# Two-layer hybrid attention transformer trunk with split-precision matmuls

A Trainium2 kernel in Tile, and a series of changes to it. Each change is traced through the code, then its result is given.

The kernel runs two transformer layers over 1024 tokens: a mixer of attention rows, an output projection, a feed-forward block and layer norms. Operands of most matmuls are split by ScalarE and VectorE (for weights also GpSimd) into a high and a low part, and `mm3` adds three TensorE products in PSUM. In the mixers, `stream` interleaves attention rows of five stages with generators that project the next group's tiles; `down` builds its output from block products in two sets of four PSUM tiles and feeds finished rows to `ln_pipe`. Tiles of one tag share the slots of their pool (30 for `g`), and scratch arrays in HBM are tiles too. The framework derives the waits that the data needs from the recorded reads and writes of each tile.

## The inputs

The reference program's inputs, by name, type and shape:

~~~text
x: float32 [1, 1024, 1024]
ab_w_in: float32 [1, 1024, 1440]
ab_q_norm: float32 [1, 384]
ab_w_uq: float32 [1, 384, 768]
ab_kv_norm: float32 [1, 256]
ab_w_ukv: float32 [1, 256, 1024]
ab_sinks: float32 [1, 8]
ab_w_out: float32 [1, 1024, 1024]
cd_w_in: float32 [1, 1024, 3080]
cd_b_forget: float32 [1, 8]
cd_rel_bias: float32 [1, 320, 8]
cd_w_out: float32 [1, 1024, 1024]
ln1_g: float32 [2, 1024]
ln1_b: float32 [2, 1024]
ffn_w_gate: float32 [2, 1024, 2816]
ffn_w_up: float32 [2, 1024, 2816]
ffn_w_down: float32 [2, 2816, 1024]
ln2_g: float32 [2, 1024]
ln2_b: float32 [2, 1024]
~~~

## The kernel

This version passes the check below. Parts that the changes do not touch are left out, as marked.

~~~python
import math
from contextlib import ExitStack
import numpy as np
import concourse.bass as bass
import concourse.tile as tile
from concourse import mybir
from concourse.masks import make_identity
from concourse._compat import with_exitstack
F32 = mybir.dt.float32
F32R = mybir.dt.float32r
AF = mybir.ActivationFunctionType
ALU = mybir.AluOpType
PSUM = bass.MemoryType.PSUM
DRAM = bass.MemoryType.DRAM
S = 1024
D = 1024
P = 128
KT = D // P
TT = S // P
HD = 64
FF = 2816
NF = FF // P
ALPHA = 4.0 ** 0.25
LN_EPS = 1e-5
RMS_EPS = 1e-6
NEG = -1e30
WC = 512
CFG = dict(gp=30, wrp=3, whp=6, sp=3, hp=6, bp=2, tp=11, pd=3, ps=2, pt=2, pv=1)
def fv(ap):
    return ap.bitcast(F32)
class Core:
    def __init__(self, ctx, tc):
        self.nc = nc = tc.nc
        self.tc = tc
        pool = lambda name, bufs, **kw: ctx.enter_context(tc.tile_pool(name=name, bufs=bufs, **kw))
        self.cp = pool("cp", 1)
        self.gp = pool("gp", CFG["gp"])
        self.wrp = pool("wrp", CFG["wrp"])
        self.whp = pool("whp", CFG["whp"])
        self.sp = pool("sp", CFG["sp"])
        self.hp = pool("hp", CFG["hp"])
        self.bp = pool("bp", CFG["bp"])
        self.tp = pool("tp", CFG["tp"])
        self.mp = pool("mp", 4)
        self.stp = pool("stp", 2)
        self.dp = pool("dp", 1, space=DRAM)
        self.pd = pool("pd", CFG["pd"], space=PSUM)
        self.ps = pool("ps", CFG["ps"], space=PSUM)
        self.pt = pool("pt", CFG["pt"], space=PSUM)
        self.pv = pool("pv", CFG["pv"], space=PSUM)
        self.n = 0
        self.wpool = True
        self.bank = 0
        self.ident = self.cp.tile([P, P], F32, name="ident")
        make_identity(nc, self.ident)
        self.mhalf = self.cp.tile([P, 1], F32, name="mhalf")
        nc.gpsimd.memset(self.mhalf, -0.5)
# ... lines 58 to 60 left out
    def g(self, dt=F32R):
        return self.gp.tile([P, 1024], dt, tag="g", name=self.nm("g"))
    def h(self, dt=F32R):
        return self.hp.tile([P, 1024], dt, tag="h", name=self.nm("h"))
    def w(self):
        return self.whp.tile([P, 2, WC], F32R, tag="wh", name=self.nm("wh"))
    def wflat(self):
        return self.w().rearrange("p l c -> p (l c)")
    def s(self):
        return self.sp.tile([P, 1024], F32, tag="s", name=self.nm("s"))
    def t(self):
        return self.tp.tile([P, 512], F32, tag="t", name=self.nm("t"))
    def b(self):
        return self.bp.tile([P, 1024], F32, tag="b", name=self.nm("b"))
    def m(self, w=1, tag="m"):
        return self.mp.tile([P, 8], F32, tag=tag, name=self.nm("m"))[:, 0:w]
    def psd(self):
        return self.pd.tile([P, 512], F32, tag="d", name=self.nm("pd"))
    def pss(self):
        return self.ps.tile([P, 512], F32, tag="s", name=self.nm("ps"))
    def pst(self):
        return self.pt.tile([P, 512], F32, tag="t", name=self.nm("pt"))
    def psv(self):
        return self.pv.tile([P, 512], F32, tag="v", name=self.nm("pv"))
    def split(self, hi, lo, src):
        self.nc.scalar.copy(hi, src)
        self.nc.vector.tensor_tensor(lo, src, fv(hi), op=ALU.subtract)
    def weight(self, src, cols, hl=None):
        raw = self.wrp.tile([P, WC], F32, tag="wr", name=self.nm("wr"))[:, 0:cols]
        if hl is None:
            hl = self.w()
        hl = hl[:, :, 0:cols]
        self.nc.sync.dma_start(raw, src)
        if self.wpool:
            self.nc.scalar.copy(hl[:, 0, :], raw)
            self.nc.gpsimd.tensor_tensor(hl[:, 1, :], raw, fv(hl[:, 0, :]), op=ALU.subtract)
        else:
            self.split(hl[:, 0, :], hl[:, 1, :], raw)
        return hl
    def ftile(self, src, tile=lambda: None):
        return [self.weight(src[i], 512, tile()) for i in range(2)]
    def mm3(self, out, stat, mov, first, last, more=False):
        for i, (a, c) in enumerate(((0, 0), (0, 1), (1, 0))):
            self.nc.tensor.matmul(out, stat[a], mov[c], start=first and i == 0, stop=last and i == 2, skip_group_check=more)
    def fproj(self, ws, xt, half):
        out = self.psd()
        for k in range(KT):
# ... lines 108 to 110 left out
        return out
    def load_row_bcast(self, ap):
        t = self.b()
        self.nc.sync.dma_start(t, ap.partition_broadcast(P))
        return t
# ... lines 116 to 121 left out
    def ln_stats(self, y):
        nc = self.nc
        st = self.stp.tile([P, 2, 6], F32, tag="st", name=self.nm("st"))
# ... lines 125 to 129 left out
    def ln_turn(self, y, xt, tt):
        nc = self.nc
        for q in range(2):
# ... lines 133 to 137 left out
            for k in range(2):
                hi, lo = (x[q * 2 + k][tt // 4][:, :, o] for x in xt)
                self.split(hi, lo, p[:, k * 256 : k * 256 + 256].rearrange("p (k c) -> p k c", k=2))
    def ln_pipe(self, y, g, b, turn, done, short=(), sums=None):
        st = {}
        nc = self.nc
        def stats(i):
            if sums is None:
                mv, r = self.ln_stats(y[i])
                return mv[:, 0:1], -1.0, r
            ns = self.m(1, "ns")
            nc.vector.tensor_scalar(ns, sums[i][:, 0:1], sums[i][:, 1:2], -1.0 / D, op0=ALU.add, op1=ALU.mult)
            sq = self.m(1, "sq")
            nc.scalar.activation(self.h(F32), y[i], AF.Square, bias=ns, accum_out=sq)
            r = self.m()
            nc.gpsimd.tensor_scalar(r, sq, 1.0 / D, LN_EPS, op0=ALU.mult, op1=ALU.add)
            r2 = self.m(1, "r2")
            nc.gpsimd.tensor_tensor(r2, r, self.mhalf, op=ALU.pow)
            return ns, 1.0, r2
        def push(i):
            if 0 <= i - 1 < TT and i - 1 not in short:
                yt = y[i - 1]
                mean, sign, r = st[i - 1]
                nm = self.m(1, "nm")
                nc.vector.scalar_tensor_tensor(nm, mean, sign, r, op0=ALU.mult, op1=ALU.mult)
                nc.scalar.activation(yt, yt, AF.Identity, bias=nm, scale=r)
                nc.vector.tensor_tensor(yt, yt, g, op=ALU.mult)
            if i < TT:
                st[i] = stats(i)
            if i in short:
                yt = y[i]
                mean, sign, r = st[i]
                for op, s, row in ((ALU.subtract if sign < 0 else ALU.add, mean, g), (ALU.mult, r, b)):
                    for o in (slice(0, 512), slice(512, D)):
                        nc.vector.scalar_tensor_tensor(yt[:, o], yt[:, o], s, row[:, o], op0=op,
                                                       op1=ALU.mult if row is g else ALU.add)
                        if row is b:
                            done(i, yt[:, o], o)
            z = i - 2
            if 0 <= z < TT and z not in short:
                nc.vector.tensor_tensor(y[z], y[z], b, op=ALU.add)
                done(z, y[z])
                if turn is not None:
                    turn(z)
            if turn is not None and i - 1 in short:
                turn(i - 1)
        return push
# ... lines 185 to 187 left out
    def feat(xt, k, half):
        return tuple(x[k // 2][half][:, k % 2, :] for x in xt)
    @staticmethod
    def feat_tt(xt, k, tt):
        o = slice(tt % 4 * P, tt % 4 * P + P)
        return tuple(x[k // 2][tt // 4][:, k % 2, o] for x in xt)
    def blocks(self):
        return {}
    def block(self, xb, name):
# ... lines 197 to 199 left out
        return xb[name]
    def turn_block(self, xb, name, src, tt):
        self.bank = (self.bank + 1) % 4
        p = (self.pst, self.psv, self.pst, self.psd)[self.bank]()
# ... lines 204 to 209 left out
    def turn_blocks(self, y, xb):
        def turn(tt):
            for i in range(2):
                self.turn_block(xb, f"b{i + 1}{1 + tt // 4}", y[tt][:, i * 512 : i * 512 + 512], tt)
        return turn
    def turn_sums(self, xr_scr, xb, tt):
# ... lines 216 to 221 left out
        for name, o, p, q in (("t1", t1, z[:, a], x[:, a]), ("t2", t2, z[:, b], t1),
                              ("t3", t3, z[:, b], z[:, a]), ("t4", t2, x[:, b], t2)):
            nc.vector.tensor_tensor(o, p, q, op=ALU.subtract)
            self.turn_block(xb, name, o, tt)
    def ffn(self, xb, y, xr_scr, wgu, wd, lng, lnb, turn_next, done, scr):
        half = NF // 2
        lo, hi = slice(0, 512), slice(512, 1024)
# ... lines 229 to 235 left out
        return self.down(y, xr_scr, ops, lng, lnb, turn_next, done)
    def hilo(self, src, hl):
        self.split(hl[:, 0], hl[:, 1], src)
        return hl
    def gate_up(self, xb, xr_scr, wgu, ops):
# ... lines 241 to 246 left out
        def load(f, i, j):
            raw = self.wrp.tile([P, WC], F32, tag="wr", name=self.nm("wr"))
            nc.sync.dma_start(raw, wgu[2 * f + i, j])
            return raw
        def prep(f, w):
            a11, a21, a22 = load(f, 0, 0), load(f, 1, 0), load(f, 1, 1)
            st = self.s()
# ... lines 254 to 280 left out
        def hidden(f, h0, h1):
# ... lines 282 to 299 left out
            put("s4", s4)
        def product(p, w, name, first=True):
            hi, lo = self.block(xb, name)
            for k in range(4):
                c = slice(k * P, k * P + P)
                self.mm3(p, (w[:, 0, c], w[:, 1, c]), (hi[k // 2][:, k % 2], lo[k // 2][:, k % 2]), first and k == 0, k == 3, not first)
# ... lines 306 to 364 left out
        for i, f in enumerate(order):
# ... lines 366 to 368 left out
            if i + 1 < NF:
                nxt = prep(order[i + 1], {})
            p1, u = head(w)
            m6(w, u)
# ... lines 373 to 376 left out
    def down(self, y, xr_scr, ops, lng, lnb, turn_next, done):
        nc = self.nc
        n = NF // 2
        lo, hi = slice(0, 512), slice(512, 1024)
        add = lambda o, x, z: nc.vector.tensor_tensor(o, x, z, op=ALU.add)
        def parts(j, a, b, homes=None):
            raw = self.g(F32)
            nc.sync.dma_start(raw[:, lo], ops[j][a])
            nc.sync.dma_start(raw[:, hi], ops[j][b])
            h, l = (next(homes) if homes else self.wflat() for _ in range(2))
            self.split(h, l, raw)
            return h, l
        def mms(p, op, mt, first, last, more=False):
            h, l = op
            c = slice(mt * P, mt * P + P)
            self.mm3(p, (h[:, c], l[:, c]), (h[:, hi], l[:, hi]), first, last, more)
        def product(p, a, b, first=True, m=n):
            for j in range(m):
                op = parts(j, a, b)
                for mt in range(4):
                    mms(p[mt], op, mt, first and j == 0, j == n - 1, not first)
        bank_a = lambda: [self.psd(), self.psd(), self.psd(), self.psv()]
        bank_b = lambda: [self.pss(), self.pss(), self.pst(), self.pst()]
        pa, pb = bank_a(), bank_b()
        product(pa, "a11", "b11")
        us = [self.s() for _ in range(2)]
        u = [us[mt // 2][:, mt % 2 * 512 : mt % 2 * 512 + 512] for mt in range(4)]
        for mt in range(4):
            nc.scalar.copy(u[mt], pa[mt])
        product(pb, "s1", "t1")
        for tt in range(TT):
            y[tt] = self.g(F32)
            nc.sync.dma_start(y[tt], xr_scr[tt * P : tt * P + P, :])
            nc.scalar.mul(y[tt], y[tt], ALPHA)
        for mt in range(4):
            add(y[4 + mt][:, hi], pb[mt], y[4 + mt][:, hi])
        product(pa, "a12", "b21", first=False)
        for mt in range(4):
            add(y[mt][:, lo], pa[mt], y[mt][:, lo])
        product(pb, "s4", "b22", first=False)
        for mt in range(4):
            add(y[mt][:, hi], pb[mt], y[mt][:, hi])
        push = self.ln_pipe(y, self.load_row_bcast(lng), self.load_row_bcast(lnb), turn_next, done, (TT - 2, TT - 1))
        pa = bank_a()
        product(pa, "s2", "t2")
        for mt in range(4):
            add(u[mt], pa[mt], u[mt])
            add(y[mt][:, hi], u[mt], y[mt][:, hi])
        pb = bank_b()
        kept = 4
        homes = iter([self.h() for _ in range(6)] + [self.s().bitcast(F32R), self.g()])
        product(pb, "s3", "t3")
        last = [parts(j, "a22", "t4", homes) for j in range(n - kept, n)]
        for mt in range(4):
            push(mt)
        for mt in range(4):
            add(u[mt], pb[mt], u[mt])
            add(y[4 + mt][:, hi], u[mt], y[4 + mt][:, hi])
            add(y[4 + mt][:, lo], u[mt], y[4 + mt][:, lo])
        pa = bank_a()
        product(pa, "a22", "t4", m=n - kept)
        for mt in range(4):
            for j in range(kept):
                mms(pa[mt], last[j], mt, False, j == kept - 1)
            add(y[4 + mt][:, lo], pa[mt], y[4 + mt][:, lo])
            push(4 + mt)
        return push
class Row:
    def __init__(self, weight, pre, a, n, t, v, m):
        self.weight, self.pre, self.stages = weight, pre, (a, n, t, v, m)
def nop():
    pass
def chain(jobs):
    ready = jobs[0][0]()
    for i, (_, body) in enumerate(jobs):
        now, ready = ready, jobs[i + 1][0]() if i + 1 < len(jobs) else None
        yield from body(now)
def drain(gen):
    for _ in gen:
        pass
class Mixers(Core):
    def stream(self, groups):
        live = []
        def step(new, pump):
            if new is not None:
                live.insert(0, [new, 0])
                new.stages[0]()
# ... lines 464 to 470 left out
            for r in live:
                r[1] += 1
            while live and live[-1][1] > 4:
                live.pop()
        for make, fill, cost in groups:
            rows = make()
# ... lines 477 to 497 left out
        drain(fill)
    def fproj_steps(self, ws, xt, half, nk, evac):
        out = self.psd()
        o = slice(half * 512, half * 512 + 512)
# ... lines 502 to 508 left out
        yield 0.0
    def tok_steps(self, xt, tt, ws, n, evac):
        p = self.psd()[:, 0:n]
        nk = len(ws)
        for k in range(nk):
            self.mm3(p, self.feat_tt(xt, k, tt), ws[k], k == 0, k == nk - 1)
            if k % 2 == 1:
                yield 6 * n / 2400.0
        evac(p, tt)
        yield 0.0
    def out_weights(self, wo, kts, j0, j1, tile):
# ... lines 520 to 523 left out
        return ws
    def out_proj(self, o_scr, x_src, ws, kts, y, push=None, more=None, sums=None):
        nc = self.nc
        load = lambda tt: self.weight(o_scr[tt, :, kts[0] : kts[-1] + 1, :].rearrange("p k c -> p (k c)"), 512)
# ... lines 528 to 568 left out
        def a():
            sb = st["s"] = self.s()
            cuts = [0, w] if w <= 512 else [0, ((nkb + 1) // 2) * P, w]
            m = -3.0e38
            for x, y in zip(cuts[:-1], cuts[1:]):
                p = self.pss()[:, 0 : y - x]
                qk(p, i, k0 * P + x, y - x)
                m0, m = m, self.m(1, "mx")
                in1 = bias(i, k0 * P + x, y - x, w - x)
                nc.vector.tensor_tensor_reduce(out=sb[:, x:y], in0=p, in1=in1, scale=1.0, scalar=m0,
                                               op0=ALU.add, op1=ALU.max, accum_out=m)
            neg = self.m(1, "neg")
            nc.vector.tensor_scalar(neg, m, -scale, 1.0, op0=ALU.mult, op1=ALU.mult)
            sm = st["sm"] = self.m(1, "sm")
            nc.scalar.activation(sb[:, 0:w], sb[:, 0:w], AF.Exp, bias=neg, scale=scale, accum_out=sm)
# ... lines 584 to 587 left out
        def t():
            sb = st["s"]
            for g in range(first // 4, last // 4 + 1):
                if g not in pair:
                    pair[g] = [self.h().rearrange("p (k q) -> p k q", q=256) for _ in range(2)]
                b0, b1 = max(4 * g, k0), min(4 * g + 4, i + 1)
                z0, z1 = max(4 * g, first), min(4 * g + 4, last + 1)
                q = slice(qi * P, qi * P + P)
                for zz in ((z0, min(b0, z1)), (max(b1, z0), z1)):
                    if zz[1] > zz[0]:
                        for x in pair[g]:
                            nc.gpsimd.memset(fv(x[:, zz[0] - 4 * g : zz[1] - 4 * g, q]), 0.0)
                if b1 <= b0:
                    continue
                tp = self.pst()
                for kb in range(b0, b1):
                    nc.tensor.transpose(tp[:, (kb - b0) * P : (kb - b0) * P + P],
                                        sb[:, (kb - k0) * P : (kb - k0) * P + P], self.ident)
                src = tp[:, 0 : (b1 - b0) * P].rearrange("p (k q) -> p k q", q=P)
                dst = slice(b0 - 4 * g, b1 - 4 * g)
                self.split(pair[g][0][:, dst, q], pair[g][1][:, dst, q], src)
# ... lines 609 to 616 left out
        def m():
            self.merge(st["pv"], 256, lambda o: store(j * 256, o), scale != 1.0)
        return Row(1.0 + nkb, pre, a, n, t, v if qi else nop, m if qi else nop)
    def merge(self, pv, w, store, spare=False):
# ... lines 621 to 628 left out
        store(o[0:HD, 0:w])
    def o_dst(self, o_scr, kt, row, q0, nq):
        a = o_scr[q0 // P : q0 // P + nq // P, row : row + HD, kt, :]
        return a.rearrange("t p c -> p t c")
    def qk64(self, qt, ql, kt):
        nc = self.nc
        def f(p, i, c, w):
            q = slice(i * P, i * P + P)
            nc.tensor.matmul(p, qt[:, q], kt[:, c : c + w], start=True, stop=False)
            nc.tensor.matmul(p, ql[:, q], kt[:, c : c + w], start=False, stop=True)
        return f
    def pair_jobs(self, xt, wqk, i0, out, open_ln=None):
        nc = self.nc
        tiles = {}
# ... lines 643 to 658 left out
        def body(evac):
            def f(ws):
                for half in range(2):
                    yield from self.fproj_steps(ws, xt, half, KT, evac)
            return f
        if open_ln is not None:
            def both(ws):
                for half in range(2):
                    yield from self.fproj_steps(ws[0], xt, half, KT, q_evac)
# ... lines 668 to 673 left out
    def v_jobs(self, xt, load, out):
        def evac(p, tt):
            if tt % 4 == 0:
                for q in range(2):
                    out.setdefault(q, []).append(self.g().rearrange("p (t h d) -> p t h d", t=4, h=2))
            for q in range(2):
                t = out[q][tt // 4][:, tt % 4]
                self.split(t[:, :, 0:HD], t[:, :, HD:P], p[:, q * P : q * P + P].rearrange("p (h d) -> p h d", d=HD))
        def body(ws):
            for tt in range(TT):
                yield from self.tok_steps(xt, tt, ws, 256, evac)
        return [(load, body)]
    def v_weights(self, src, nchunk):
        ws = [self.weight(src[i], 512) for i in range(nchunk)]
        return [(w[:, 0, c : c + 256], w[:, 1, c : c + 256]) for w in ws for c in (0, 256)]
    def mixer_cd(self, xt, wqk, wv, wf, bf, relb, o_scr, c_scr, out_early, open_ln):
        nc = self.nc
        st = {}
# ... lines 692 to 702 left out
        drain(chain(first[:1] + [(lambda: self.weight(wf, 64), gate)] + first[1:]))
        def make(n):
            def rows():
                typ, pair = n // 4, n % 4
# ... lines 707 to 735 left out
        def f(i, c, w, rest):
            t = self.t()[:, 0:w]
            if c + w < (i + 1) * P:
                nc.scalar.activation(t, bt[0][:, c : c + w], AF.Identity, bias=cq[:, i, head : head + 1], scale=-1.0)
            else:
                nc.gpsimd.tensor_scalar(t, bt[0][:, c : c + w], -1.0, cq[:, i, head : head + 1], op0=ALU.mult, op1=ALU.add)
                nc.gpsimd.affine_select(out=t[:, w - P : w], in_=t[:, w - P : w], pattern=[[-1, P]],
                                        compare_op=ALU.is_ge, fill=NEG, base=0, channel_multiplier=1)
            return t
        return f
    def forget_gate(self, xt, w, bf, c_scr):
        nc = self.nc
        z = self.cp.tile([P, 8, 8], F32, name="fz")
        bfb = self.cp.tile([P, 8], F32, name="bfb")
# ... lines 750 to 789 left out
        cq = self.cp.tile([P, 8, 8], F32, name="cq")
# ... lines 791 to 795 left out
    def swa_kv(self, xt, wqs, sinks, w):
        nc = self.nc
        sk = self.cp.tile([P, 8], F32, name="sk")
        nc.sync.dma_start(sk, sinks.partition_broadcast(P))
        nsk = self.cp.tile([P, 8], F32, name="nsk")
# ... lines 801 to 827 left out
    def swa_q_jobs(self, g, xt, wqs, out):
        nc = self.nc
        hr, lr = slice(g * HD, g * HD + HD), slice(HD - g * HD, P - g * HD)
        def evac(pr):
            def f(p, o):
                if len(out) < 2 * pr + 2:
                    out.extend(self.g() for _ in range(2))
                for z in range(2):
                    t = out[pr * 2 + z]
                    pz = p[z * HD : z * HD + HD]
                    nc.scalar.mul(t[hr, o], pz, 0.125)
                    nc.vector.scalar_tensor_tensor(t[lr, o], pz, 0.125, fv(t[hr, o]), op0=ALU.mult, op1=ALU.subtract)
            return f
        def body(pr):
            def f(ws):
                for half in range(2):
                    yield from self.fproj_steps(ws, xt, half, KT, evac(pr))
            return f
        return [(lambda pr=pr: self.ftile(wqs[2 + g * 2 + pr]), body(pr)) for pr in range(2)]
    def swa_rows(self, g, qs, swab, o_scr):
        bt = {}
        def pre():
            bt[0] = self.b().rearrange("p (h k) -> p h k", k=256)
            self.nc.sync.dma_start(bt[0], swab[g])
        return [self.swa_row(g, i, qs, bt, pre if i == 0 else nop, o_scr) for i in range(TT)]
    def swa_row(self, g, i, qs, bt, pre, o_scr):
        nc = self.nc
        kk, kl, vs, sk, nsk = self.swa_state
# ... lines 856 to 861 left out
        def a():
            sb = st["s"] = self.s().rearrange("p (h k) -> p h k", k=256)
            mx = self.m(4, "mx")
            for hp in range(2):
                p = self.pss().rearrange("p (h k) -> p h k", k=256)
                for z in range(2):
                    h = hp * 2 + z
                    nc.tensor.matmul(p[:, z, 0:kw], qs[h][:, q], kk[g][:, ks], start=True, stop=False)
                    nc.tensor.matmul(p[:, z, 0:kw], qs[h][:, q], kl[g][:, ks], start=False, stop=True)
                for z in range(2):
                    h = hp * 2 + z
                    nc.vector.tensor_tensor_reduce(out=sb[:, h, 0:kw], in0=p[:, z, 0:kw], in1=bt[0][:, h, 256 - kw : 256],
                                                   scale=1.0, scalar=-3.0e38, op0=ALU.add, op1=ALU.max,
                                                   accum_out=mx[:, h : h + 1])
            neg, es, sm = (self.m(4, x) for x in ("neg", "es", "sm"))
            st["es"], st["sm"] = es, sm
            nc.vector.scalar_tensor_tensor(neg, mx, -1.0, nsk[:, g4], op0=ALU.mult, op1=ALU.min)
            nc.vector.tensor_tensor(es, sk[:, g4], neg, op=ALU.add)
            for h in range(4):
                nc.scalar.activation(sb[:, h, 0:kw], sb[:, h, 0:kw], AF.Exp, bias=neg[:, h : h + 1], accum_out=sm[:, h : h + 1])
            nc.scalar.activation(es, es, AF.Exp)
# ... lines 883 to 888 left out
        def t():
            sb = st["s"]
            pt = st["pt"] = [self.h().rearrange("p (k c) -> p k c", c=512) for _ in range(2)]
            for kb in range(nkb):
                tp = self.pst()
                for h in range(4):
                    nc.tensor.transpose(tp[:, h * P : h * P + P], sb[:, h, kb * P : kb * P + P], self.ident)
                self.split(pt[0][:, kb, :], pt[1][:, kb, :], tp)
        def v():
            pv = st["pv"] = self.psv()
            for kb in range(nkb):
                for l in range(2):
                    nc.tensor.matmul(pv, vs[g][:, k0 + kb, :], st["pt"][l][:, kb, :],
                                     start=kb + l == 0, stop=kb == nkb - 1 and l == 1)
        def m():
            def store(o):
                ov = o.rearrange("d (a b q) -> d b a q", a=2, b=2)
                for par in range(2):
                    nc.sync.dma_start(o_scr[i, par * HD : par * HD + HD, 4 + g * 2 : 6 + g * 2, :], ov[:, par])
            self.merge(st["pv"], 512, store)
        return Row(1.0, pre, a, n, t, v, m)
    def latent_jobs(self, xt, wcq, wkv, rope_t, cq_scr, kv_scr, kr_scr):
        nc = self.nc
        tab = self.cp.tile([P, 2, 8, 16], F32, name="ropet")
        nc.sync.dma_start(tab, rope_t)
        def weights(src, cols):
            hl = [self.weight(src[k], cols, None if k < 4 else self.g().rearrange("p (l c) -> p l c", l=2)) for k in range(KT)]
            return [(w[:, 0], w[:, 1]) for w in hl]
        def kv_evac(p, tt):
            kp = self.t()
            nc.gpsimd.memset(kp[:, 0:P], 0.0)
            x1, x2 = p[:, 256:272], p[:, 272:288]
            cs, sn = tab[:, 0, tt, :], tab[:, 1, tt, :]
            a = lambda i: kp[:, 128 + i * 16 : 144 + i * 16]
            for i, (x, f) in enumerate(((x1, cs), (x2, sn), (x1, sn), (x2, cs))):
                nc.vector.tensor_tensor(a(i), x, f, op=ALU.mult)
            for dst in (16, 64):
                nc.vector.tensor_tensor(kp[:, dst : dst + 16], a(0), a(1), op=ALU.subtract)
                nc.vector.tensor_tensor(kp[:, dst + 32 : dst + 48], a(2), a(3), op=ALU.add)
            self.rms_store(p[:, 0:256], 256, kv_scr[tt])
            pend.append((kp, tt))
            if len(pend) > 1:
                kr_out()
        def kr_out():
            kp, tt = pend.pop(0)
            t = self.pst()[:, 0:P]
            nc.tensor.transpose(t, kp[:, 0:P], self.ident)
            kt = self.t().bitcast(F32R).rearrange("p (l c) -> p l c", l=2)[:, :, 0:P]
            self.split(kt[:, 0], kt[:, 1], t)
            for l in range(2):
                nc.sync.dma_start(kr_scr[l, :, tt * P : tt * P + P], fv(kt[:, l]))
        pend = []
        def cq_body(ws):
            for tt in range(TT):
                yield from self.tok_steps(xt, tt, ws, 384, lambda p, tt: self.rms_store(p, 384, cq_scr[tt]))
        def kv_body(ws):
            for tt in range(TT):
                yield from self.tok_steps(xt, tt, ws, 288, kv_evac)
            kr_out()
        return [(lambda: weights(wcq, 384), cq_body), (lambda: weights(wkv, 288), kv_body)]
    def rms_store(self, p, n, dst):
        nc = self.nc
        c = self.t()[:, 0:n]
        ss = self.m(1, "ss")
        nc.scalar.activation(c, p, AF.Square, accum_out=ss)
        r = self.m()
        nc.gpsimd.tensor_scalar(r, ss, 1.0 / n, RMS_EPS, op0=ALU.mult, op1=ALU.add)
        r2 = self.m(1, "r2")
        nc.gpsimd.tensor_tensor(r2, r, self.mhalf, op=ALU.pow)
        nc.vector.tensor_scalar(c, p, r2, 1.0, op0=ALU.mult, op1=ALU.mult)
        nc.sync.dma_start(dst, c)
    def mla(self, cq_scr, kv_scr, kr_scr, qr_scr, gains, wuq, wuk, wuv, rope_f, o_scr):
        nc = self.nc
        gn = self.cp.tile([P, 5], F32, name="gains")
        nc.sync.dma_start(gn, gains)
        zb = []
        qk, vs = [{} for _ in range(4)], [{} for _ in range(2)]
        st = {}
        def prep():
            full = lambda: [t[:, h * 512 : h * 512 + 512] for t in (self.g(),) for h in range(2)]
            pairs = lambda: [self.g().rearrange("p (k c) -> p k c", k=2) for _ in range(2)]
            lone = lambda: [t.unsqueeze(1) for t in full()]
            cqt = st["cq"] = [[pairs(), lone()] for _ in range(2)]
            ckt = st["ck"] = [[pairs()] for _ in range(2)]
            for tt in range(TT):
                c = self.g(F32)
                nc.sync.dma_start(c[:, 0:384], cq_scr[tt])
                nc.sync.dma_start(c[:, 384:640], kv_scr[tt])
                for ct, n, off in ((cqt, 3, 0), (ckt, 2, 3)):
                    t = self.psd()
                    for k in range(n):
                        nc.tensor.transpose(t[:, k * P : k * P + P], c[:, (off + k) * P : (off + k + 1) * P], self.ident)
                    for k in range(n):
                        gk = gn[:, off + k : off + k + 1]
                        tk = t[:, k * P : k * P + P]
                        hi, lo = self.feat_tt(ct, k, tt)
                        nc.scalar.mul(hi, tk, gk)
                        nc.vector.scalar_tensor_tensor(lo, tk, gk, fv(hi), op0=ALU.mult, op1=ALU.subtract)
                    yield 0.11 * n
            cs, sn = self.g(F32), self.g(F32)
            nc.sync.dma_start(cs, rope_f[0])
            nc.sync.dma_start(sn, rope_f[1])
            w = [[self.weight(wuq[4 + i], 384)] for i in range(2)]
            for half in range(2):
                pp = []
                for i in range(2):
                    yield from self.fproj_steps(w[i], cqt, half, 3, lambda p, o: pp.append(p))
                o = slice(half * 512, half * 512 + 512)
                for r, (a, b, op) in enumerate(((cs, sn, ALU.subtract), (sn, cs, ALU.add))):
                    uv = self.g(F32)
                    u, v = uv[:, 0:512], uv[:, 512:1024]
                    nc.vector.tensor_tensor(u, pp[0], a[:, o], op=ALU.mult)
                    nc.vector.tensor_tensor(v, pp[1], b[:, o], op=ALU.mult)
                    nc.vector.tensor_tensor(u, u, v, op=op)
                    hl = self.g()
                    self.split(hl[:, 0:512], hl[:, 512:1024], u)
                    for l in range(2):
                        nc.sync.dma_start(qr_scr[l, r, :, o], fv(hl[:, l * 512 : l * 512 + 512]))
        def pair_jobs(n):
            def body(key, nk, rope):
                def f(w):
                    ct = st["c" + key]
                    dst = qk[n][key] = [[self.g() for _ in range(2)] for _ in range(2)]
                    rope(dst)
                    def evac(p, o):
                        for z in range(2):
                            r = slice(z * HD, z * HD + HD)
                            self.split(dst[z][0][r, o], dst[z][1][r, o], p[r])
                    for half in range(2):
                        yield from self.fproj_steps([w], ct, half, nk, evac)
                return f
            def q_rope(d):
                for l in range(2):
                    for r in range(2):
                        src = qr_scr[l, r, n * 32 : n * 32 + 32, :]
                        nc.sync.dma_start(fv(d[0][l][HD + r * 32 : HD + r * 32 + 32, :]), src)
                        nc.sync.dma_start(fv(d[1][l][r * 32 : r * 32 + 32, :]), src)
            def k_rope(d):
                for l in range(2):
                    nc.sync.dma_start(fv(d[0][l][HD:P, :]), kr_scr[l, HD:P, :])
                    nc.sync.dma_start(fv(d[1][l][0:HD, :]), kr_scr[l, 0:HD, :])
            jobs = [(lambda: self.weight(wuq[n], 384), body("q", 3, q_rope)), (lambda: self.weight(wuk[n], 256), body("k", 2, k_rope))]
            if n % 2 == 0:
                g = n // 2
                def v_body(ws):
                    return self.v_jobs(st["ck"], None, vs[g])[0][1](ws)
                jobs.append((lambda: self.v_weights(wuv[g : g + 1], 1), v_body))
            return jobs
        def make(n):
            def rows():
                r = []
                if not zb:
                    zb.append(self.b())
                    nc.gpsimd.memset(zb[0][:, 0:640], 0.0)
                    nc.gpsimd.memset(zb[0][0:HD, 576:640], NEG)
                for hh in range(2):
                    def f(p, i, c, w, q=qk[n]["q"][hh], k=qk[n]["k"][hh]):
                        self.mm3(p, (q[0][:, i * P : i * P + P], q[1][:, i * P : i * P + P]),
                                 (k[0][:, c : c + w], k[1][:, c : c + w]), True, True)
                    bias = lambda i, c, w, rest: zb[0][:, 640 - w : 640] if rest == w else zb[0][:, 0:w]
                    vt = lambda kb, v=vs[n // 2][n % 2], hh=hh: v[kb // 4][:, kb % 4, hh, :]
                    dst = lambda q0, o, hh=hh: nc.sync.dma_start(self.o_dst(o_scr, n, hh * HD, q0, 256),
                                                                 o.rearrange("p (t c) -> p t c", c=P))
                    r += self.attention_rows(nop, f, bias, vt, 96.0 ** -0.5, lambda i: 0, dst)
                return r
            return rows
        return prep, pair_jobs, make
    def mixer_ab(self, xt, w0, a, scr, o_scr, out_early):
        cq_scr, kv_scr = scr("cq_scr", [TT, P, 384]), scr("kv_scr", [TT, P, 256])
        kr_scr, qr_scr = scr("kr_scr", [2, P, S]), scr("qr_scr", [2, 2, P, S])
        self.swa_kv(xt, a["ab_f"], a["sinks"], w0)
        q0, q1 = [], []
        drain(chain(self.swa_q_jobs(0, xt, a["ab_f"], q0)))
        prep, pair_jobs, make = self.mla(cq_scr, kv_scr, kr_scr, qr_scr, a["gains"], a["uq"], a["uk"], a["uv"], a["rope_f"], o_scr)
        def fill0():
            yield from chain(self.latent_jobs(xt, a["ab_cq"], a["ab_kv"], a["rope_t"], cq_scr, kv_scr, kr_scr)
                             + self.swa_q_jobs(1, xt, a["ab_f"], q1))
        def fill1():
            yield from prep()
            yield from chain(pair_jobs(0))
        groups = [(lambda: self.swa_rows(0, q0, a["swab"], o_scr), fill0(), 76.0),
                  (lambda: self.swa_rows(1, q1, a["swab"], o_scr), fill1(), 38.0)]
        for n in range(4):
            groups.append((make(n), chain(pair_jobs(n + 1)) if n < 3 else out_early(), (13.0, 18.2, 13.0, 34.0)[n]))
        self.stream(groups)
@with_exitstack
def tile_hybrid_trunk(ctx, tc, x, xT, ab_f, ab_cq, ab_kv, uq, uk, uv, gains, sinks, ab_wo, cd_f, cd_v, cd_wf, bf, relb, cd_wo,
                      ln1g, ln1b, wgu, wd, ln2g, ln2b, swab, rope_t, rope_f, out, layers=2):
    nc = tc.nc
    c = Mixers(ctx, tc)
    scr = lambda name, shape: c.dp.tile(shape, F32, name=c.nm(name))
    xt = c.new_xt()
    a = dict(ab_f=ab_f, ab_cq=ab_cq, ab_kv=ab_kv, uq=uq, uk=uk, uv=uv, gains=gains, sinks=sinks, swab=swab, rope_t=rope_t, rope_f=rope_f)
    w0 = c.ftile(ab_f[0])
    for half in range(2):
        o = slice(half * 512, half * 512 + 512)
        for k in range(KT):
# ... lines 1086 to 1088 left out
            nc.sync.dma_start(rk, xT[k * P : k * P + P, o])
            c.split(*c.feat(xt, k, half), rk)
    x_src = x
    for layer in range(layers):
        o_scr = scr(f"o_scr{layer}", [TT, P, KT, P])
        y = [None] * TT
        wo = cd_wo if layer else ab_wo
        early, late = ([0, 1, 2, 3], [4, 5, 6, 7]) if layer else ([4, 5, 6, 7], [0, 1, 2, 3])
        late_ws = []
        def out_early(y=y, o_scr=o_scr, x_src=x_src, wo=wo, early=early, late=late, late_ws=late_ws):
            y[:] = [c.g(F32) for _ in range(TT)]
            yield from c.out_proj(o_scr, x_src, c.out_weights(wo, early, 0, 8, c.g), early, y)
# ... lines 1101 to 1117 left out
        else:
            x_src = scr("x_scr", [S, D])
            done = lambda tt, yt, o=slice(0, D), x_scr=x_src: nc.gpsimd.dma_start(x_scr[tt * P : tt * P + P, o], yt)
            made = []
            def turn(tt, made=made, y2=y2):
                if not made:
                    made.append(c.new_xt())
                c.ln_turn(y2[tt], made[0], tt)
        open_ln = c.ffn(xb, y2, xr_scr, wgu[layer], wd[layer], ln2g[layer], ln2b[layer], turn, done, scr)
        if turn is not None:
            xt = made[0]
    open_ln(TT)
    open_ln(TT + 1)
def _ftiles(w):
    k, f = w.shape
    n = max(1, k // 512)
    return w.reshape(n, k // P // n, P, f // P, P).transpose(3, 0, 2, 1, 4).reshape(f // P, n, P, k // n)
def _rows(w, per):
    k, f = w.shape
    return w.reshape(k // P // per, per, P, f).transpose(0, 2, 1, 3).reshape(k // P // per, P, per * f)
def _layout(i):
    f32 = np.float32
    a = {n: np.asarray(v) for n, v in i.items()}
    x = a["x"][0]
    w = a["ab_w_in"][0]
    cq, ckv, kr, qs, ks, vs = np.split(w, np.cumsum([384, 256, 32, 512, 128]), axis=1)
    r = {"x": x, "xT": x.T}
    r["ab_f"] = _ftiles(np.concatenate([ks, vs, qs], 1))
    r["ab_cq"] = _rows(cq, 1)
    kv = np.concatenate([ckv, kr], 1)
    r["ab_kv"] = _rows(kv, 1)
    u = a["ab_w_uq"][0].reshape(384, 8, 96)
    nope = u[:, :, :64].reshape(384, 512)
    x1 = u[:, :, 64:80].reshape(384, 128)
    x2 = u[:, :, 80:96].reshape(384, 128)
    r["uq"] = _ftiles(np.concatenate([nope, x1, x2], 1))[:, 0]
    u = a["ab_w_ukv"][0].reshape(256, 8, 128)
    kn, vv = u[:, :, :64].reshape(256, 512), u[:, :, 64:].reshape(256, 512)
    r["uk"] = _ftiles(kn)[:, 0]
    r["uv"] = np.stack([_rows(t, 2)[0] for t in (vv[:, :256], vv[:, 256:])])
    r["gains"] = np.concatenate([a["ab_q_norm"][0].reshape(3, P).T, a["ab_kv_norm"][0].reshape(2, P).T], 1)
    r["sinks"] = a["ab_sinks"]
    r["ab_wo"] = a["ab_w_out"][0]
    w = a["cd_w_in"][0]
    qf, kf, vf, fl, qc, kc, vc = np.split(w, np.cumsum([512, 512, 512, 8, 512, 512]), axis=1)
    ft = [np.stack([_ftiles(q), _ftiles(k)], 1).reshape(8, 2, P, 512) for q, k in ((qf, kf), (qc, kc))]
    r["cd_f"] = np.concatenate(ft, 0)
    r["cd_v"] = np.concatenate([_rows(t, 2) for t in (vf[:, :256], vf[:, 256:], vc[:, :256], vc[:, 256:])], 0)
    r["cd_wf"] = _rows(fl, 8)[0]
    r["bf"] = a["cd_b_forget"]
    dist = 512 + np.arange(P)[:, None] - np.arange(640)[None, :]
    r["relb"] = a["cd_rel_bias"][0].T[:, np.clip(dist, -63, 256) + 63]
    r["cd_wo"] = a["cd_w_out"][0]
    for n in ("ln1_g", "ln1_b", "ln2_g", "ln2_b"):
        r[n.replace("_", "")] = a[n][:, None, :]
    r["wgu"] = np.stack([np.stack([_ftiles(a["ffn_w_gate"][l]), _ftiles(a["ffn_w_up"][l])], 1).reshape(2 * NF, 2, P, 512) for l in range(2)])
    r["wd"] = a["ffn_w_down"]
    d = 128 + np.arange(P)[:, None] - np.arange(256)[None, :]
    sl = np.exp2(-np.arange(1, 9, dtype=f32)).astype(f32)
    bias = -sl[:, None, None] * np.abs(d).astype(f32)
    rr, ss = np.arange(P)[:, None], np.arange(256)[None, :]
    ok = np.where(rr < 64, ss < 192, ss >= 64)
    bias = np.where(ok, bias, f32(NEG)).astype(f32)
    r["swab"] = bias.reshape(2, 4, P, 256).transpose(0, 2, 1, 3)
    inv = (f32(10000.0) ** (-np.arange(0, 32, 2, dtype=f32) / f32(32))).astype(f32)
    ang = np.arange(S, dtype=f32)[:, None] * inv[None, :]
    cos, sin = np.cos(ang).astype(f32), np.sin(ang).astype(f32)
    r["rope_t"] = np.stack([t.reshape(8, P, 16).transpose(1, 0, 2) for t in (cos, sin)], 1)
    r["rope_f"] = np.stack([np.tile(t.T, (8, 1)) for t in (cos, sin)])
    return r
_ARGS = ["x", "xT", "ab_f", "ab_cq", "ab_kv", "uq", "uk", "uv", "gains", "sinks", "ab_wo", "cd_f", "cd_v", "cd_wf", "bf", "relb",
         "cd_wo", "ln1g", "ln1b", "wgu", "wd", "ln2g", "ln2b", "swab", "rope_t", "rope_f"]
def kernel(**inputs):
# ... lines 1191 to 1195 left out
    for name in _ARGS:
        v = np.ascontiguousarray(lay[name])
        arrays[f"in_{name}"] = v
        args.append(nc.dram_tensor(f"in_{name}", v.shape, mybir.dt.from_np(v.dtype), kind="ExternalInput").ap())
    args.append(nc.dram_tensor("out_x", (S, D), F32, kind="ExternalOutput").ap())
# ... lines 1201 to 1205 left out
~~~

## The check

Each version is built for the chip and then run in the instruction-level simulator with its race detector on. The run must end, and the outputs must be finite and agree with the reference within bounds. A version can fail by a data race (a PSUM bank conflict among them), a semaphore race, a deadlock, NaN or inf, wrong values, a read of memory that it has not written, or a refusal by the build. The simulator fills memory that was never written with NaN and refuses most reads of bytes that still belong to an earlier tile. Tile gives a tile its slot at its first write; tiles of one tag take their slots in the order in which the code first writes them, while other ready work may be reordered; a deadlock over slots is found when the kernel is built.

## Change 1, to the kernel above

This one passes the check and is taken as given; a later change starts from it.

~~~diff
--- before.py
+++ after.py
@@ -1033,7 +1033,7 @@
                 def v_body(ws):
                     return self.v_jobs(st["ck"], None, vs[g])[0][1](ws)
                 jobs.append((lambda: self.v_weights(wuv[g : g + 1], 1), v_body))
-            return jobs
+            return jobs[1:] + jobs[:1] if n == 0 else jobs
         def make(n):
             def rows():
                 r = []
~~~

## Change 2, to the kernel above

This one passes the check and is taken as given; a later change starts from it.

~~~diff
--- before.py
+++ after.py
@@ -390,8 +390,9 @@
             h, l = op
             c = slice(mt * P, mt * P + P)
             self.mm3(p, (h[:, c], l[:, c]), (h[:, hi], l[:, hi]), first, last, more)
-        def product(p, a, b, first=True, m=n):
+        def product(p, a, b, first=True, m=n, between=lambda j: None):
             for j in range(m):
+                between(j)
                 op = parts(j, a, b)
                 for mt in range(4):
                     mms(p[mt], op, mt, first and j == 0, j == n - 1, not first)
~~~

## Change 3, on top of change 2

~~~diff
--- before.py
+++ after.py
@@ -417,7 +417,9 @@
         product(pb, "s4", "b22", first=False)
         for mt in range(4):
             add(y[mt][:, hi], pb[mt], y[mt][:, hi])
-        push = self.ln_pipe(y, self.load_row_bcast(lng), self.load_row_bcast(lnb), turn_next, done, (TT - 2, TT - 1))
+        turns = []
+        put_off = None if turn_next is None else lambda tt: turns.append(lambda: turn_next(tt))
+        push = self.ln_pipe(y, self.load_row_bcast(lng), self.load_row_bcast(lnb), put_off, done, (2, 3, 6, 7))
         pa = bank_a()
         product(pa, "s2", "t2")
         for mt in range(4):
@@ -435,12 +437,14 @@
             add(y[4 + mt][:, hi], u[mt], y[4 + mt][:, hi])
             add(y[4 + mt][:, lo], u[mt], y[4 + mt][:, lo])
         pa = bank_a()
-        product(pa, "a22", "t4", m=n - kept)
+        product(pa, "a22", "t4", m=n - kept, between=lambda j: turns.pop(0)() if turns and j % 2 == 1 else None)
         for mt in range(4):
             for j in range(kept):
                 mms(pa[mt], last[j], mt, False, j == kept - 1)
             add(y[4 + mt][:, lo], pa[mt], y[4 + mt][:, lo])
             push(4 + mt)
+            while turns:
+                turns.pop(0)()
         return push
 class Row:
     def __init__(self, weight, pre, a, n, t, v, m):
~~~

Every turn of `ln_pipe` is stored in `turns`, to be run inside the `"a22"` product or after a `push` in `down`, and tiles 2 and 3 join `short`. Two things are to be checked: whether the PSUM tiles of `ln_turn` get slots while `pa` is accumulating, and whether every closure put into `turns`, by whichever `push` call, is run before its part of `xt` is read.

`pa = bank_a()` holds the three `pd` slots and the one `pv` slot while `"a22"` accumulates. The two `ps` and two `pt` tiles of `pb` were last read by the `add` lines printed above it, so four of the eight PSUM slots are free then. PSUM is not what decides.

`n` is 11 and `kept` is 4, so `j` runs from 0 to 6 with three odd steps. With `short` (2, 3, 6, 7), `push(2)` and `push(3)` store turns 0, 1 and 2, and the odd steps run them. `push(4)` stores 3, `push(6)` stores 4, `push(7)` stores 5 and 6; `while turns` runs each. Turn 7 is reached only with `i` 8, after `return push`. That call appends to `turns`, a local list whose two popping places lie in the finished body of `down`.

So columns 384:512 of the half 1 tiles of `xt` are never written. `fproj_steps(ws[0], xt, half, KT, q_evac)` needs half 1, of which `feat` hands out all 512 columns, and it reads bytes that still belong to an earlier tile.

Verdict: it reads memory that it has not written, or goes out of bounds.

Result: the version read memory that it had not written, or went out of bounds.

~~~text
RuntimeError: Attempt to read data for sbuf tensor g_2463_11463 (id: 1762) accessed memory that's potentially conflicting with
  - g_2415_11233 (line 62, id: 1718)
~~~

## Change 4, on top of change 1

~~~diff
--- before.py
+++ after.py
@@ -907,10 +907,12 @@
                     nc.sync.dma_start(o_scr[i, par * HD : par * HD + HD, 4 + g * 2 : 6 + g * 2, :], ov[:, par])
             self.merge(st["pv"], 512, store)
         return Row(1.0, pre, a, n, t, v, m)
-    def latent_jobs(self, xt, wcq, wkv, rope_t, cq_scr, kv_scr, kr_scr):
+    def latent_jobs(self, xt, wcq, wkv, gains, rope_t, cq_scr, kv_scr, kr_scr):
         nc = self.nc
         tab = self.cp.tile([P, 2, 8, 16], F32, name="ropet")
         nc.sync.dma_start(tab, rope_t)
+        gn = self.cp.tile([P, 640], F32, name="gains")
+        nc.sync.dma_start(gn, gains.partition_broadcast(P))
         def weights(src, cols):
             hl = [self.weight(src[k], cols, None if k < 4 else self.g().rearrange("p (l c) -> p l c", l=2)) for k in range(KT)]
             return [(w[:, 0], w[:, 1]) for w in hl]
@@ -925,7 +927,7 @@
             for dst in (16, 64):
                 nc.vector.tensor_tensor(kp[:, dst : dst + 16], a(0), a(1), op=ALU.subtract)
                 nc.vector.tensor_tensor(kp[:, dst + 32 : dst + 48], a(2), a(3), op=ALU.add)
-            self.rms_store(p[:, 0:256], 256, kv_scr[tt])
+            self.rms_store(p[:, 0:256], 256, kv_scr[tt], gn[:, 384:640])
             pend.append((kp, tt))
             if len(pend) > 1:
                 kr_out()
@@ -940,13 +942,13 @@
         pend = []
         def cq_body(ws):
             for tt in range(TT):
-                yield from self.tok_steps(xt, tt, ws, 384, lambda p, tt: self.rms_store(p, 384, cq_scr[tt]))
+                yield from self.tok_steps(xt, tt, ws, 384, lambda p, tt: self.rms_store(p, 384, cq_scr[tt], gn[:, 0:384]))
         def kv_body(ws):
             for tt in range(TT):
                 yield from self.tok_steps(xt, tt, ws, 288, kv_evac)
             kr_out()
         return [(lambda: weights(wcq, 384), cq_body), (lambda: weights(wkv, 288), kv_body)]
-    def rms_store(self, p, n, dst):
+    def rms_store(self, p, n, dst, gain):
         nc = self.nc
         c = self.t()[:, 0:n]
         ss = self.m(1, "ss")
@@ -955,12 +957,10 @@
         nc.gpsimd.tensor_scalar(r, ss, 1.0 / n, RMS_EPS, op0=ALU.mult, op1=ALU.add)
         r2 = self.m(1, "r2")
         nc.gpsimd.tensor_tensor(r2, r, self.mhalf, op=ALU.pow)
-        nc.vector.tensor_scalar(c, p, r2, 1.0, op0=ALU.mult, op1=ALU.mult)
+        nc.vector.scalar_tensor_tensor(c, p, r2, gain, op0=ALU.mult, op1=ALU.mult)
         nc.sync.dma_start(dst, c)
-    def mla(self, cq_scr, kv_scr, kr_scr, qr_scr, gains, wuq, wuk, wuv, rope_f, o_scr):
-        nc = self.nc
-        gn = self.cp.tile([P, 5], F32, name="gains")
-        nc.sync.dma_start(gn, gains)
+    def mla(self, cq_scr, kv_scr, kr_scr, qr_scr, wuq, wuk, wuv, rope_f, o_scr):
+        nc = self.nc
         zb = []
         qk, vs = [{} for _ in range(4)], [{} for _ in range(2)]
         st = {}
@@ -970,26 +970,24 @@
             lone = lambda: [t.unsqueeze(1) for t in full()]
             cqt = st["cq"] = [[pairs(), lone()] for _ in range(2)]
             ckt = st["ck"] = [[pairs()] for _ in range(2)]
-            for tt in range(TT):
-                c = self.g(F32)
-                nc.sync.dma_start(c[:, 0:384], cq_scr[tt])
-                nc.sync.dma_start(c[:, 384:640], kv_scr[tt])
-                for ct, n, off in ((cqt, 3, 0), (ckt, 2, 3)):
-                    t = self.psd()
-                    for k in range(n):
-                        nc.tensor.transpose(t[:, k * P : k * P + P], c[:, (off + k) * P : (off + k + 1) * P], self.ident)
-                    for k in range(n):
-                        gk = gn[:, off + k : off + k + 1]
-                        tk = t[:, k * P : k * P + P]
-                        hi, lo = self.feat_tt(ct, k, tt)
-                        nc.scalar.mul(hi, tk, gk)
-                        nc.vector.scalar_tensor_tensor(lo, tk, gk, fv(hi), op0=ALU.mult, op1=ALU.subtract)
-                    yield 0.11 * n
+            def turn(ct, n, src, tt):
+                c = self.t()[:, 0 : n * P]
+                nc.sync.dma_start(c, src[tt])
+                t = self.psd()
+                for k in range(n):
+                    nc.tensor.transpose(t[:, k * P : k * P + P], c[:, k * P : k * P + P], self.ident)
+                for k in range(0, n, 2):
+                    w = min(2, n - k)
+                    hi, lo = (x[k // 2][tt // 4][:, :, tt % 4 * P : tt % 4 * P + P] for x in ct)
+                    self.split(hi, lo, t[:, k * P : (k + w) * P].rearrange("p (k c) -> p k c", k=w))
+                return 0.11 * n
             cs, sn = self.g(F32), self.g(F32)
             nc.sync.dma_start(cs, rope_f[0])
             nc.sync.dma_start(sn, rope_f[1])
             w = [[self.weight(wuq[4 + i], 384)] for i in range(2)]
             for half in range(2):
+                for tt in range(half * 4, half * 4 + 4):
+                    yield turn(cqt, 3, cq_scr, tt)
                 pp = []
                 for i in range(2):
                     yield from self.fproj_steps(w[i], cqt, half, 3, lambda p, o: pp.append(p))
@@ -1004,6 +1002,8 @@
                     self.split(hl[:, 0:512], hl[:, 512:1024], u)
                     for l in range(2):
                         nc.sync.dma_start(qr_scr[l, r, :, o], fv(hl[:, l * 512 : l * 512 + 512]))
+            for tt in range(TT):
+                yield turn(ckt, 2, kv_scr, tt)
         def pair_jobs(n):
             def body(key, nk, rope):
                 def f(w):
@@ -1059,9 +1059,9 @@
         self.swa_kv(xt, a["ab_f"], a["sinks"], w0)
         q0, q1 = [], []
         drain(chain(self.swa_q_jobs(0, xt, a["ab_f"], q0)))
-        prep, pair_jobs, make = self.mla(cq_scr, kv_scr, kr_scr, qr_scr, a["gains"], a["uq"], a["uk"], a["uv"], a["rope_f"], o_scr)
+        prep, pair_jobs, make = self.mla(cq_scr, kv_scr, kr_scr, qr_scr, a["uq"], a["uk"], a["uv"], a["rope_f"], o_scr)
         def fill0():
-            yield from chain(self.latent_jobs(xt, a["ab_cq"], a["ab_kv"], a["rope_t"], cq_scr, kv_scr, kr_scr)
+            yield from chain(self.latent_jobs(xt, a["ab_cq"], a["ab_kv"], a["gains"], a["rope_t"], cq_scr, kv_scr, kr_scr)
                              + self.swa_q_jobs(1, xt, a["ab_f"], q1))
         def fill1():
             yield from prep()
@@ -1155,7 +1155,7 @@
     kn, vv = u[:, :, :64].reshape(256, 512), u[:, :, 64:].reshape(256, 512)
     r["uk"] = _ftiles(kn)[:, 0]
     r["uv"] = np.stack([_rows(t, 2)[0] for t in (vv[:, :256], vv[:, 256:])])
-    r["gains"] = np.concatenate([a["ab_q_norm"][0].reshape(3, P).T, a["ab_kv_norm"][0].reshape(2, P).T], 1)
+    r["gains"] = np.concatenate([a["ab_q_norm"][0], a["ab_kv_norm"][0]])
     r["sinks"] = a["ab_sinks"]
     r["ab_wo"] = a["ab_w_out"][0]
     w = a["cd_w_in"][0]
~~~

The norm gains move from the `mla` transposes into `rms_store` as a row broadcast over partitions, and `prep` turns `cqt` by halves and `ckt` last, through `t` tiles. Two things are to be checked: whether `gains.partition_broadcast(P)` on the reshaped array fills `gn` as [P, 640], and whether `turn` writes every part of `cqt` and `ckt` before `fproj_steps` or `v_jobs` reads it.

`r["gains"]` is now the concatenation of `a["ab_q_norm"][0]` and `a["ab_kv_norm"][0]`, 384 + 256 = 640 floats in one row. `gains.partition_broadcast(P)` repeats that row over 128 partitions, the shape of `self.cp.tile([P, 640], F32, name="gains")`. The slices `gn[:, 0:384]` and `gn[:, 384:640]` match `n` 384 and 256. In `scalar_tensor_tensor(c, p, r2, gain, ...)` only `p` lies in PSUM, which keeps to the one PSUM tensor input that the Trainium skill, "PSUM — Partial Sum Buffer", allows a VectorE instruction.

For `cqt`, `turn` writes both rows of `x[0][tt // 4]` at `k` 0 and the single row of `x[1][tt // 4]` at `k` 2; for `ckt`, `k` 0 covers both rows. Each call fills 128 columns. The four calls over `range(half * 4, half * 4 + 4)` fill all 512 columns of a half before `fproj_steps(w[i], cqt, half, 3, ...)` reads it. Eight calls of `turn(ckt, 2, kv_scr, tt)` close `prep`, and `fill1` starts `chain(pair_jobs(0))` after them, so the key and value jobs read a full `ckt`. Each `t` tile of `turn` is read only by the transposes of its own call, so a wait for its slot closes no circle.

Verdict: it passes the check.

Result: the version passed the check.

## Change 5, on top of change 4

~~~diff
--- before.py
+++ after.py
@@ -1033,7 +1033,7 @@
                 def v_body(ws):
                     return self.v_jobs(st["ck"], None, vs[g])[0][1](ws)
                 jobs.append((lambda: self.v_weights(wuv[g : g + 1], 1), v_body))
-            return jobs[1:] + jobs[:1] if n == 0 else jobs
+            return jobs
         def make(n):
             def rows():
                 r = []
~~~

The rotation of the pair 0 jobs is removed, so `pair_jobs(0)` again emits the query projection before the key and value projections. Two things are to be checked: whether the query job's four `g` tiles get slots when `q_rope` first writes them, ahead of the key and value tiles, and whether the `q_rope` reads of `qr_scr` are ordered after the writes that `prep` makes.

`body("q", 3, q_rope)` creates four tiles with `self.g()`, and `rope(dst)` writes them before `fproj_steps` starts. In tag order they follow the last `ckt` tile of `prep`. `cqt` and `ckt` keep 6 + 4 slots; four query tiles make 14, and four key and four value tiles make 22 against `gp=30`. `cs`, `sn`, `uv` and `hl` are last read inside `prep`. The tiles of `q1` are read by `swa_row`, whose printed stages ask for no `g` tile, so a wait for their slots needs no later `g` tile.

`prep` stores `qr_scr[l, r, :, o]` for two `l`, two `r` and both halves, thus all 128 rows and 1024 columns; for pair 0 `q_rope` reads rows 0:32. Both sides use `nc.sync`, and by the Trainium skill, "DMA: Bandwidth & Descriptors", a shared queue does not order them: the reader must wait for the writer's completion semaphore. `qr_scr` is a tile of `c.dp`, so its recorded writes give that wait, and `fill1` traces `prep` before the chain.

Verdict: it passes the check.

Result: the version passed the check.
